# A change to a kernel

A Trainium2 kernel in raw Bass. Each change is traced through the code before it is run; then its result is given, and at the end why.

## The inputs

From the reference program:

~~~python
D_MODEL = 1024
BATCH = 1
SEQ = 256
DEPTH = 2
F32 = jnp.float32
EPS = 1e-6
MEM_LEN = 256
MAX_POS_OFFSET = 1024
SSM_WIDTH = 512
SSM_GROUP = 16
SSM_GROUPS = SSM_WIDTH // SSM_GROUP
SSM_STATE = 64
DT_MIN = 1e-3
DT_MAX = 1e-1
ATT_HEAD_DIM = 64
ATT_SLOTS = 4
DIL_PAIRS = ((128, 1), (512, 4), (2048, 16))
N_DIL = len(DIL_PAIRS)
ATT_HEADS = ATT_SLOTS * N_DIL
ATT_WIDTH = ATT_HEADS * ATT_HEAD_DIM
ATT_OUT = ATT_SLOTS * ATT_HEAD_DIM
BLOCK = 128
ROPE_THETA = 10000.0
X_HEADS = 4
X_HEAD_DIM = 128
X_WIDTH = X_HEADS * X_HEAD_DIM
N_BRANCH = 3
IN_COLS = SSM_WIDTH + 3 * ATT_WIDTH + X_WIDTH + N_BRANCH * D_MODEL
D_FF = 2816
N_EXPERTS = 8
TOP_K = 2
D_FF_EXPERT = 3584
N_DENSE = (DEPTH + 1) // 2
N_MOE = DEPTH // 2
kernel_name = 'hybrid_s5_dilated_memory_moe_block'
~~~

The reference program's inputs, by name, type and shape:

~~~text
x: float32 [1, 256, 1024]
mem: float32 [1, 256, 1024]
positions: int32 [1, 256]
norm_mix: float32 [2, 1024]
w_in: float32 [2, 1024, 6400]
ssm_a_re: float32 [2, 32, 64]
ssm_a_im: float32 [2, 32, 64]
ssm_log_dt: float32 [2, 32]
ssm_b_re: float32 [2, 32, 64, 16]
ssm_b_im: float32 [2, 32, 64, 16]
ssm_c_re: float32 [2, 32, 16, 64]
ssm_c_im: float32 [2, 32, 16, 64]
ssm_d: float32 [2, 512]
ssm_w_glu: float32 [2, 512, 1024]
w_ssm_out: float32 [2, 512, 1024]
att_q_norm: float32 [2, 64]
att_k_norm: float32 [2, 64]
w_att_out: float32 [2, 256, 1024]
norm_mem: float32 [2, 1024]
w_mem_kv: float32 [2, 1024, 1024]
mem_q_norm: float32 [2, 128]
mem_k_norm: float32 [2, 128]
w_mem_out: float32 [2, 512, 1024]
w_o: float32 [2, 1024, 1024]
norm_ffn: float32 [2, 1024]
ffn_w_gate: float32 [1, 1024, 2816]
ffn_w_up: float32 [1, 1024, 2816]
ffn_w_down: float32 [1, 2816, 1024]
moe_w_router: float32 [1, 1024, 8]
moe_w_gate: float32 [1, 8, 1024, 3584]
moe_w_up: float32 [1, 8, 1024, 3584]
moe_w_down: float32 [1, 8, 3584, 1024]
~~~

## The kernel

This version passes the check below. Parts that the changes do not touch are left out, as marked.

~~~python
import math
from contextlib import ExitStack
import numpy as np
import concourse.bass as bass
from concourse import mybir
F32 = mybir.dt.float32
F32R = mybir.dt.float32r
I32 = mybir.dt.int32
ALU = mybir.AluOpType
ACT = mybir.ActivationFunctionType
AX = mybir.AxisListType
P = 128
BANK = 512
# ... lines 14 to 21 left out
def decoder_trunk(nc, x_in, mem_in, positions, norm_mix, w_in, a_re, a_im, log_dt, b_re, b_im,
                  c_re, c_im, ssm_d, w_glu, w_ssm_out, g_q, g_k, w_att_out, norm_mem, w_mem_kv,
                  g_mq, g_mk, w_mem_out, w_o, norm_ffn, ffn_gate, ffn_up, ffn_down, router,
                  moe_gate, moe_up, moe_down, out, dbg=None):
    _, SEQ, D = x_in.shape
    MEM = mem_in.shape[1]
    L = norm_mix.shape[0]
    C = SEQ // P
    KD = D // P
    COLS = w_in.shape[2]
    GROUPS, STATE = a_re.shape[1:]
# ... lines 33 to 38 left out
    HD = g_q.shape[1]
# ... lines 40 to 44 left out
    AW = HEADS * HD
# ... lines 46 to 50 left out
    NE = router.shape[2]
    FE = moe_gate.shape[3]
    assert SEQ == MEM == 2 * P and 2 * STATE == P and L == 2 and HD == 64 and XD == P
    TILE = 2048
    KT = TILE // BANK
# ... lines 56 to 60 left out
    NF = FF // 256
    FFN_TILES = 3 * NF
# ... lines 63 to 68 stand in the diff
    DOWN_TILES = FE // 2 // (2 * P)
    assert BLOCK <= BANK and 2 * DOWN_TILES * 2 * P == FE and WIDE == 2 * DOWN_TILES * P
    assert COLS == IN_FULL * BANK + 256 and FF % 256 == 0 and FE % BANK == 0 and NF % 2 == 1
# ... lines 72 to 74 left out
    def sem(name):
        if name not in sems:
            sems[name] = ctx.enter_context(nc.semaphore(name))
        return sems[name]
    def buffers(stack):
        return lambda name, shape, dt=F32: stack.enter_context(nc.sbuf_tensor(name, shape, dt))
    with ctx:
        sb = buffers(ctx)
        ps = ctx.enter_context(nc.psum_tensor("ps", [P, 8, BANK], F32))
        def renamed(name, shape, dt):
            with ExitStack() as place:
                return place.enter_context(nc.sbuf_tensor(name, shape, dt))
# ... lines 87 to 96 left out
        gates = renamed("gates", [P, 3, BLOCK], F32)
        xT_hi = sb("xT_hi", [P, KD, SEQ], F32R)
        ring_lo = renamed("ring_lo", [P, R, TILE], F32R)
        with ExitStack() as idle_ring:
            aT_last = buffers(idle_ring)("aT_last", [P, 2, BANK], F32R)
            h_lo = buffers(idle_ring)("h_lo", [P, C, D], F32R)
            xe = buffers(idle_ring)("xe", [P, KD, 2 * P])
        last_hi, last_lo = aT_last[:, 0], aT_last[:, 1]
        ring = sb("ring", [P, R, TILE])
        ident = sb("ident", [P, P])
        ones = sb("ones", [P, P])
        before = sb("before", [P, P])
        ramp_i = sb("ramp_i", [P, SEQ], I32)
        ramp = sb("ramp", [P, SEQ])
# ... lines 111 to 123 left out
        with ExitStack() as idle_memory:
            gain_row = buffers(idle_memory)("gain_row", [P, D])
            taken = buffers(idle_memory)("taken", [P, D])
# ... lines 127 to 199 left out
        fb = buffers(ffn)
# ... lines 201 to 213 left out
        slot_ramp = fb("slot_ramp", [P, P])
        routes = fb("routes", [P, C, NE, 4], F32R)
# ... lines 216 to 220 left out
        row_i = fb("row_i", [P, 2, 2], I32)
        slot_gate = fb("slot_gate", [P, 2, 2])
        last_dispT = fb("last_dispT", [P, 2, C * P], F32R)
        acts = renamed("acts", [P, 3, BLOCK], F32)
        xe_hi = fb("xe_hi", [P, KD, P], F32R)
        xe_lo = fb("xe_lo", [P, KD, P], F32R)
        y_rows = renamed("y_rows", [P, D], F32)
        y_hi = fb("y_hi", [P, D], F32R)
        y_part = renamed("y_part", [P, D], F32)
        y_lo = fb("y_lo", [P, D], F32R)
        disp_plain = renamed("disp_plain", [P, C, 2, P], F32)
        disp = fb("disp", [P, C, 2, P], F32R)
        dispT = fb("dispT", [P, C * P], F32R)
        lg = fb("lg", [P, C, NE])
        cmp_ = fb("cmp", [P, 2, C, NE, NE])
        tie = fb("tie", [P, NE, NE])
        sel = fb("sel", [P, C, NE], F32R)
        rank = fb("rank", [P, C, NE])
        gate = fb("gate", [P, C, NE])
# ... lines 240 to 246 stand in the diff
        rows = nc.dram_tensor("rows", [SEQ + P, D], F32).ap()
        def by_rows(t):
# ... lines 249 to 253 left out
        def hidden_place(n):
            if KD <= n < KD + RD:
                r = (n - KD + 2) % RD
                return ring_d[:, r, 0:WIDE], (full_d[r], 16 * EARLIER[r])
            m = n if n < KD else n - RD
# ... lines 259 to 271 stand in the diff
            return 0 if h == 1 else h // 4 + 1 if h % 4 == 2 and h < HALVES - 2 else None
        def activations(h):
            return aT if h < HALVES - 1 else aT_end
        def by_quarters(t):
            return t.rearrange("p (b i j) -> p i b j", i=4, j=GROUP)
# ... lines 277 to 281 left out
        def spread(a, axis, n):
            a = a.unsqueeze(axis)
            shape = list(a.shape)
            shape[axis] = n
            return a.to_broadcast(shape)
# ... lines 287 to 291 left out
        ADD_BY_ROWS = ((0, 0), (0, 1), (1, 0), (1, 1))
        ADD_BY_HALVES = ((0, 0), (1, 0), (0, 1), (1, 1))
# ... lines 294 to 301 left out
        memory = (xT_hi, mem_lo)
# ... lines 303 to 425 left out
        def _(sp):
# ... lines 427 to 442 left out
            for g, n in ((ssm_d, L * KS), (g_mq, L), (g_mk, L)):
                sp.dma_start(par_rows[o:o + n, :], g.rearrange("l (k p) -> (l k) p", p=P)).then_inc(sem("par_loaded"), 16)
# ... lines 445 to 448 left out
            sp.dma_start(x[:], x_in[0].rearrange("(c p) d -> p c d", p=P)).then_inc(sem("x_loaded"), 16)
            load(2, mix_tiles(0)[2])
            sp.dma_start(pos_i[:], positions.rearrange("o (c p) -> p (o c)", p=P)).then_inc(sem("pos_loaded"), 16)
            for l in range(L):
# ... lines 453 to 455 left out
                if l == 0:
                    n0 = MIX_TILES
                    def load_pair(n, f, half, shift=0):
                        rows = slice(half * KT * P, (half + 1) * KT * P)
                        gate, up = (w[0][rows, bass.ds(f * 256, 256)].rearrange("(k p) n -> p k n", p=P)
                                    for w in (ffn_gate, ffn_up))
                        v = load(n, gate, shift, KT, slice(0, 256))
                        sp.dma_start(v[:, :, 256:BANK], up).then_inc(up_full[n % R], 16)
# ... lines 464 to 470 left out
                    with sp.Fori(2, NF) as f:
                        load_pair(n0 + 5, f, 0, f - 2)
                        load_pair(n0 + 6, f, 1, f - 2)
                        load(n0 + 7, down_tile(f - 1), f - 2)
                    load(n0 + 3 * NF - 1, down_tile(NF - 1))
# ... lines 476 to 481 stand in the diff
                    sp.wait_ge(sem("hidden_tiles_used"), before_ + 1 + (0 if before_ < KD else RD))
                elif n == RH - 1:
                    sp.wait_ge(sem("logits_done"), 1)
                elif n == KD:
                    sp.wait_ge(sem("merged_ready"), 2 * L)
                    sp.wait_ge(sem("mixer_hi_ready"), 2 * L * MIX_TILES)
# ... lines 488 to 495 stand in the diff
                if n >= RD:
                    sp.wait_ge(sem("down_tiles_used"), n - RD + 1)
# ... lines 498 to 510 stand in the diff
                    load_downs(t - 1, 0)
                    for n in range(2 * KD * t + KD, 2 * KD * (t + 1)):
                        load_hidden(n)
                    load_downs(t - 1, 1)
            for part in range(2):
                load_downs(HALVES - 1, part)
            def load_e(p, e, src):
                sp.wait_ge(sem("lo_ready"), FFN_TILES + MOE_TILES * e + p - RM + 1)
                v = expert_tile(p).rearrange("p (k n) -> p k n", n=src.shape[2])
                sp.dma_start(v, src).then_inc(full_h[p % RM], 16)
            def moe_src(e, f, i):
                w = (moe_gate, moe_gate, moe_up, moe_up)[i]
                src = w[0].rearrange("e k n -> (e k) n")[
                    bass.ds(e * D + (i % 2) * KT * P, KT * P), bass.ds(f * BANK, BANK)]
                return src.rearrange("(k p) n -> p k n", p=P)
            def moe_down_src(e, f, i):
                src = moe_down[0].rearrange("e k n -> (e k) n")[
# ... lines 528 to 544 left out
            sp.wait_ge(sem("routed"), 1)
# ... lines 546 to 556 left out
        def _(pool):
            built = sem("pool_chain")
            n = [0]
            def chain(ins):
                n[0] += 1
                ins.then_inc(built, 1)
                pool.wait_ge(built, n[0])
# ... lines 564 to 574 left out
            def second_input(l):
# ... lines 576 to 591 left out
                for r, (p, q, op) in enumerate(((g_re, g_im, ALU.subtract), (g_im, g_re, ALU.add))):
                    nc.gpsimd.tensor_tensor(u, b_raw[:, 0], p, ALU.mult)
                    chain(nc.gpsimd.tensor_tensor(w, b_raw[:, 1], q, ALU.mult))
                    for g in range(2):
                        rows = slice(g * STATE, (g + 1) * STATE)
# ... lines 597 to 652 left out
            for l in range(L):
# ... lines 654 to 659 left out
                for v in range(NV):
# ... lines 661 to 667 left out
                    if v == 3 and l == 0:
                        pool.wait_ge(sem("qk_squared"), 1)
                        chain(nc.gpsimd.tensor_scalar(flat(rqk), flat(rqk), 1.0 / HD, EPS, ALU.mult, ALU.add))
                        for heads, done in ((slice(0, HEADS), "q_rs"), (slice(HEADS, 2 * HEADS), "qk_rs")):
                            nc.gpsimd.tensor_tensor(rqk2[:, :, heads], rqk[:, :, heads],
                                                    half_neg[:, 0:C * HEADS].rearrange("p (c h) -> p c h", c=C),
                                                    ALU.pow).then_inc(sem(done), 1)
# ... lines 675 to 681 left out
                    nc.gpsimd.tensor_tensor(w[:, :, 1, :], wc[:, :, 1, :], wp[:, :, 0, :], ALU.add).then_inc(
# ... lines 683 to 688 left out
                rsqrt_mean(rs[:, 2:2 + C], ss[:, 2:2 + C], D, (sem("x_squared"), 2 * l + 2), sem("x_rs"))
# ... lines 690 to 695 left out
            def expert_rows():
                pool.wait_ge(sem("memT_scaled"), 1)
                pool.dma_start(gain_row[:], norm_ffn[1:2, :].to_broadcast([P, D])).then_inc(sem("gain_row_loaded"), 16)
# ... lines 699 to 702 left out
                nc.gpsimd.tensor_scalar(spare_row[:], token[:, 0:1], float(SEQ), None, ALU.add)
                nc.gpsimd.tensor_copy(routes[:, :, :, 0], spread(token[:], 2, NE))
                nc.gpsimd.tensor_copy(routes[:, :, :, 1], ones[:, 0:C * NE].rearrange("p (c e) -> p c e", c=C)).then_inc(
# ... lines 706 to 712 stand in the diff
                    chain(nc.gpsimd.tensor_tensor(row_of[:], row_of[:], spare_row[:].to_broadcast([P, 2]), ALU.mult))
                    chain(nc.gpsimd.tensor_tensor(row_of[:], row_of[:], v[:, :, 0], ALU.add))
                    if pair > 1:
                        pool.wait_ge(sem("rows_added"), 16 * 2 * (pair - 1))
                    chain(nc.gpsimd.tensor_copy(row_i[:, pair % 2], row_of[:]))
# ... lines 718 to 741 stand in the diff
            expert_rows()
        @block.tensor
        def _(pe):
# ... lines 745 to 772 left out
            def part(n, i, tiles, lhs, k_tile, width=BANK, between=None):
# ... lines 774 to 814 left out
            def mixer(l):
# ... lines 816 to 954 left out
                def scores(u):
# ... lines 956 to 963 left out
                    for g in (0, 2, 1):
                        hd = g * SLOTS + s
                        o = head_row(g, s)
                        bank, col = 4 + score_column(c, g) // BANK, score_column(c, g) % BANK
# ... lines 968 to 1156 left out
            def experts():
# ... lines 1158 to 1234 left out
                def slot_rows(pair):
# ... lines 1236 to 1241 left out
                    for i in range(2):
                        for c in range(C):
                            last = nc.tensor.matmul(ps[:, 3, 4 * i:4 * i + 4], disp[:, c, i, :],
                                                    routes[:, c, 2 * pair + i, :], start=c == 0, stop=c == C - 1,
                                                    skip_group_check=True)
                    last.then_inc(sem("slot_values_done"), 1)
                def taken_transposes(e, part):
                    pe.wait_ge(sem("rows_taken"), 16 * (e - 1))
# ... lines 1250 to 1257 stand in the diff
                def columns_product(h, banks):
                    e, own = h // 2, h // 2 % 2 * P
                    for k in range(KD):
# ... lines 1261 to 1264 left out
                        elif h > 2 and h % 2 == 0 and k % KT == 0:
                            pe.wait_ge(sem("xe_taken"), 2 * (e - 2) + k // KT + 1)
# ... lines 1267 to 1273 stand in the diff
                                                        xe[:, k, own + GROUP * g:own + GROUP * (g + 1)],
                                                        w[:, i], start=k == 0, stop=k == KD - 1,
                                                        skip_group_check=True)
                        last.then_inc(sem("hidden_tiles_used"), 1)
                def gate_columns(h):
                    if h == 1:
                        pe.wait_ge(sem("gates_ready"), 1)
# ... lines 1281 to 1283 left out
                def up_columns(h):
                    if h > 0:
                        pe.wait_ge(sem("gates_ready"), h + 1)
                    columns_product(h, 4 if h == 0 else 0)
                def down_columns(h, part):
                    e = h // 2
                    pe.wait_ge(sem("aT_ready"), h + 1)
                    if h % 2 == 0 and part == 0 and e > 0:
                        pe.wait_ge(sem("y_taken"), e)
                    for i in ((0, 1, 2), (3, 4, 5, 6))[part]:
                        n = down_tiles[0]
                        down_tiles[0] += 1
# ... lines 1296 to 1302 stand in the diff
                                                        activations(h)[:, 2 * i + odd, GROUP * g:GROUP * (g + 1)],
                                                        w[:, odd, half * BANK:(half + 1) * BANK],
                                                        start=first and (only or odd == 0),
                                                        stop=end and (only or odd == 1), skip_group_check=True)
# ... lines 1307 to 1315 left out
                def last_combine():
                    pe.wait_ge(sem("dispatchT_ready"), 1)
                    for c, half in ADD_BY_HALVES:
# ... lines 1319 to 1326 left out
                        nc.tensor.matmul(o, t, y_lo[:, d], start=False, stop=True).then_inc(sem("combined"), 1)
# ... lines 1328 to 1402 left out
                def one_pass(pair0):
                    gather(pair0, 0)
                    gather(pair0, 1, 4)
                    gate_first(2 * pair0 - NE)
                    with pe.Fori(0, NE // 2 - 1) as p:
                        expert(p + pair0, 0, False)
                        expert(p + pair0, 1, False)
                    expert(NE // 2 - 1 + pair0, 0, False)
                    expert(NE // 2 - 1 + pair0, 1, True)
                first_pass()
                pe.wait_ge(sem("routed"), 1)
# ... lines 1414 to 1423 left out
        def _(act):
            emptied = [0]
            cols = [0]
# ... lines 1427 to 1451 left out
            def take_columns(dst, swapped=None):
                act.wait_ge(sem("columns_done"), cols[0] + 1)
                pair, width = 2 * (cols[0] % 2), dst.shape[2]
                for c in range(C):
                    moves = [(dst[:, c, :], ps[:, pair + c, 0:width])]
                    if swapped is not None:
                        rest, four = ((o, o + width // 2) for o in (width // 2 - swapped, swapped))
                        moves = [(dst[:, c, rest[0]:rest[1]], ps[:, pair + c, rest[0]:rest[1]])]
                        put, own = (t.rearrange("p (i h d) -> p i h d", h=2, d=HD) for t in (
# ... lines 1461 to 1854 left out
            def experts():
# ... lines 1856 to 1859 left out
                nc.scalar.activation(ones_r[:], ones[:], ACT.Copy).then_inc(sem("places_operands_ready"), 1)
# ... lines 1861 to 1875 left out
                for c in range(C):
                    nc.scalar.activation(h_hi[:, c, :], x[:, c, :], ACT.Copy, scale=rs[:, 2 + c:3 + c]).then_inc(
# ... lines 1878 to 1882 left out
                def gathered_high(pair, odd, half):
                    k = slice(half * KT, (half + 1) * KT)
                    act.wait_ge(sem("xe_scaled"), 2 * gathers_before(pair) + 1 + half)
                    nc.scalar.activation(xe_hi[:, k], xe[:, k, odd * P:(odd + 1) * P], ACT.Copy).then_inc(
                        sem("xe_hi_ready"), 1)
                def gate_silu(h):
                    act.wait_ge(sem("hidden_tiles_used"), 2 * KD * h + KD)
                    if h == 0:
# ... lines 1891 to 1902 stand in the diff
                    if pair > 1:
                        act.wait_ge(sem("slots_ready"), pair - 1)
                    nc.scalar.activation(slot_values[:, pair % 2].rearrange("p i v -> p (i v)"), ps[:, 3, 0:8],
                                         ACT.Copy).then_inc(sem("slot_values_taken"), 1)
                def last_rows():
                    act.wait_ge(sem("dispatchT_done"), 1)
                    nc.scalar.activation(flat(last_dispT), ps[:, 2, :], ACT.Copy).then_inc(sem("dispatchT_ready"), 1)
# ... lines 1910 to 1917 stand in the diff
                        if slots_at(h) is not None:
                            take_slots(slots_at(h))
# ... lines 1920 to 1922 left out
                def expert(pair, odd, last_one):
# ... lines 1924 to 1928 left out
                    def silu(a, gate_done):
                        act.wait_ge(sem("split_used"), gate_done)
                        act.wait_ge(sem("act_ready"), a)
                        nc.scalar.activation(gate_act[:], ps[:, 0, :], ACT.Silu).then_inc(sem("silu_done"), 1)
                    def act_hi(a, down_done, dst=aT_hi):
                        act.wait_ge(sem("actT_done"), a)
                        act.wait_ge(sem("split_used"), down_done)
                        nc.scalar.activation(dst[:, 0:BANK], ps[:, 2, :], ACT.Copy).then_inc(sem("aT_hi_ready"), 1)
# ... lines 1937 to 1967 left out
                def one_pass(pair0):
                    base = 2 * pair0 - NE
                    for i in range(3):
                        split(i, base)
                    for half in range(2):
                        gathered_high(pair0, 0, half)
                    for p in range(NE // 2):
                        expert(p + pair0, 0, False)
                        expert(p + pair0, 1, p == NE // 2 - 1)
                first_pass()
                act.wait_ge(sem("routed"), 1)
# ... lines 1979 to 1987 left out
        def _(dve):
            done = sem("vector_chain")
            n = [0]
            V = nc.vector
            def chain(ins):
                n[0] += 1
                ins.then_inc(done, 1)
                dve.wait_ge(done, n[0])
# ... lines 1996 to 2104 left out
            def state_matrices(l):
# ... lines 2106 to 2113 left out
                for r, (p, q, op) in enumerate(((f_re, f_im, ALU.subtract), (f_im, f_re, ALU.add))):
                    V.tensor_tensor(b_tmp, b_raw[:, 0], p, ALU.mult)
                    chain(V.tensor_tensor(b_tmp2, b_raw[:, 1], q, ALU.mult))
                    for g in range(2):
                        rows = slice(g * STATE, (g + 1) * STATE)
# ... lines 2119 to 2122 left out
            def even(t):
# ... lines 2124 to 2222 left out
            def attention_inputs(l):
# ... lines 2224 to 2228 left out
                def rotate(i, rows=range(C)):
                    dve.wait_ge(sem("columns_used"), COL_TILES * l + 2 + (3, 4)[i])
                    some = slice(rows[0], rows[-1] + 1)
                    own = z[:, :, Q0 + i * AW:Q0 + (i + 1) * AW]
# ... lines 2233 to 2331 left out
            cols = [0]
            def gate_of(b, half):
                return z[:, :, GATE0 + b * D + half * BANK:GATE0 + b * D + (half + 1) * BANK]
            def gated(b, half):
# ... lines 2336 to 2338 left out
                dst = merged[:, :, half * BANK:(half + 1) * BANK] if b == 0 else g
# ... lines 2340 to 2475 left out
            def route():
# ... lines 2477 to 2485 left out
                mine = spread(lg[:], 3, NE)
                other = spread(lg[:], 2, NE)
# ... lines 2488 to 2498 left out
                V.tensor_tensor(lg[:], lg[:], spread(rstat[:, 0:2], 2, NE), ALU.subtract).then_inc(
                    sem("logits_ready"), 1)
                normed_rows_low(0)
                dve.wait_ge(sem("places_done"), 1)
# ... lines 2503 to 2513 stand in the diff
                V.scalar_tensor_tensor(out=h_lo[:, c, :], in0=x[:, c, :], scalar=rs[:, 2 + c:3 + c],
                                       in1=h_hi[:, c, :].bitcast(F32), op0=ALU.mult, op1=ALU.subtract).then_inc(
                                           sem("h_ready"), 1)
            def route_weights():
                dve.wait_ge(sem("routes_exp"), 1)
                chain(V.tensor_tensor(gate[:], lg[:], sel[:].bitcast(F32), ALU.mult))
# ... lines 2520 to 2534 stand in the diff
                    k = slice(half * KT, (half + 1) * KT)
                    dve.wait_ge(sem("gathered"), 2 * gathers_before(pair) + 1 + half)
                    V.tensor_tensor(xe[:, k], ps[:, bank:bank + 2, :].rearrange("p b (k t) -> p (b k) t", t=2 * P),
                                    spread(gains[:, 2, 1, k], 2, 2 * P), ALU.mult).then_inc(sem("xe_scaled"), 1)
                def gathered_low(e, odd, half):
                    k = slice(half * KT, (half + 1) * KT)
                    dve.wait_ge(sem("xe_hi_ready"), 2 * e + 1 + half)
                    V.tensor_tensor(xe_lo[:, k], xe[:, k, odd * P:(odd + 1) * P], xe_hi[:, k].bitcast(F32),
# ... lines 2543 to 2570 stand in the diff
                        dve.wait_ge(sem("rows_added"), 16 * e)
                    third = slice(2 * GROUP, 3 * GROUP)
                    for half in range(2):
# ... lines 2574 to 2581 stand in the diff
                            for g in range(2):
                                q = down_quarter(1, g, 0)
                                last = V.tensor_copy(y_rows[GROUP * g:GROUP * (g + 1), o],
                                                     ps[GROUP * q:GROUP * (q + 1), 5, :])
# ... lines 2586 to 2638 stand in the diff
                    ci = combines_before(2 * pair + odd)
                    a0 = NF + NFE * e
# ... lines 2641 to 2674 left out
                    if last_one:
                        rest = slice(BANK, D)
                        dve.wait_ge(sem("y_half_hi_ready"), e // NE + 2)
                        V.tensor_tensor(y_lo[:, 0:BANK], y[:, 0:BANK], y_hi[:, 0:BANK].bitcast(F32),
                                        ALU.subtract).then_inc(sem("y_half_ready"), 1)
                    dve.wait_ge(sem("y_hi_ready"), ci + 1)
                    V.tensor_tensor(y_lo[:, rest], y[:, rest], y_hi[:, rest].bitcast(F32),
                                    ALU.subtract).then_inc(sem("y_ready"), 1)
# ... lines 2683 to 2686 left out
                def one_pass(pair0):
                    base = 2 * pair0 - NE
                    dispatch(0)
                    for i in range(3):
                        split(i, base)
                    for half in range(2):
                        scale_gathered(pair0, half, 6 - 2 * half)
                        gathered_low(base, 0, half)
                    expert(0, pair0, 0, True, False)
                    expert(1, pair0, 1, False, False)
                    with dve.Fori(1, NE // 2 - 1) as p:
                        expert(2 * p, p + pair0, 0, False, False)
                        expert(2 * p + 1, p + pair0, 1, False, False)
                    expert(NE - 2, NE // 2 - 1 + pair0, 0, False, False)
                    expert(NE - 1, NE // 2 - 1 + pair0, 1, False, True)
                first_pass()
                dve.wait_ge(sem("routed"), 1)
# ... lines 2704 to 2712 stand in the diff
                ssm_setup(l)
                ssm(l)
# ... lines 2715 to 2724 left out
def kernel(**inputs):
# ... lines 2726 to 2731 left out
    for name in _INS:
        a = _np.ascontiguousarray(inputs[name])
        arrays[f"in_{name}"] = a
        args.append(nc.dram_tensor(f"in_{name}", a.shape, _mybir.dt.from_np(a.dtype), kind="ExternalInput").ap())
    shape = inputs["x"].shape
    args.append(nc.dram_tensor("out", shape, _mybir.dt.float32, kind="ExternalOutput").ap())
# ... lines 2738 to 2740 left out
~~~

## The check

Each version is built for the chip and then run in the instruction-level simulator with its race detector on. The run must end, and the outputs must be finite and agree with the reference within bounds. A version can fail by a data race, a semaphore race, a deadlock, NaN or inf, wrong values, a read of memory that it has not written, or a refusal by the build. The simulator fills memory that was never written with NaN and refuses most reads of bytes that still belong to an earlier tile.

## Change 1, to the kernel above

~~~diff
--- before.py
+++ after.py
@@ -63,6 +63,8 @@
     NFE = FE // BANK
     MOE_TILES = 6 * NFE
     CAP, GROUP = 3 * 32, 32
+    FIXED, SHORT = 2, 2
+    SORTED = NE - FIXED
     HALVES, BLOCK = 2 * NE, FE // 8
     WIDE = 4 * BLOCK
     RH, RD = KD, 7
@@ -240,7 +242,14 @@
         slot_of = fb("slot_of", [P, C, NE + 1])
         rstat = fb("rstat", [P, 8])
         most = fb("most", [P, 1], I32)
-        last_ramps = fb("last_ramps", [P, 2, P])
+        counts = fb("counts", [P, NE])
+        place = fb("place", [P, SORTED])
+        at_place = fb("at_place", [P, SORTED, SORTED])
+        order = fb("order", [P, SORTED])
+        order_i = fb("order_i", [P, SORTED], I32)
+        slot_at = fb("slot_at", [P, C, NE])
+        gate_at = fb("gate_at", [P, C, NE])
+        spill = fb("spill", [P, NE])
         ffn.close()
         TURNS = MOE_TILES // RM
         sums = nc.dram_tensor("sums", [SEQ + P, D], F32).ap()
@@ -259,13 +268,22 @@
             return hidden_tile(m % RH), (full_h[m % RH], 16 * (m // RH + 1))
         def hidden_tile(k):
             return ring_h[:, k, :] if k < RH - 1 else hT[:].rearrange("p k t -> p (k t)")[:, 0:WIDE]
+        def down_rounds(e):
+            return DOWN_ROUNDS if groups(e) == 3 else SHORT_ROUNDS
         def down_quarter(n, group, odd):
             return (3, 1)[n] if odd and group == 2 else (group + 2 * n) % 4
+        SHORT_ROUNDS = tuple(tuple((odd, half, g) for half in range(2) for g in range(2)) for odd in range(2))
         DOWN_ROUNDS = (((0, 0, 0), (0, 0, 1), (0, 0, 2), (0, 1, 1)),
                        ((0, 1, 2), (1, 0, 1), (0, 1, 0), (1, 0, 2)),
                        ((1, 0, 0), (1, 1, 2), (1, 1, 0), (1, 1, 1)))
         def taken_blocks(part):
             return range(part * KT, (part + 1) * KT)
+        def groups(e):
+            return 3 if e < NE - SHORT else 2
+        def slots(e):
+            return GROUP * groups(e)
+        def last_rows_of(half):
+            return slice(2 * GROUP * half, 2 * GROUP * (half + 1))
         def rows_at(h):
             return (h // 2 + 1, h % 2) if 2 <= h < HALVES - 2 else None
         def slots_at(h):
@@ -476,6 +494,11 @@
             sp.dma_start(rt[:], router[0].rearrange("(k p) e -> p k e", p=P)).then_inc(sem("router_loaded"), 16)
             sp.wait_ge(sem("slot_used"), L * (UNITS + 2))
             sp.wait_ge(sem("probsT_ready"), L * UNITS)
+            experts_at = list(range(FIXED))
+            def load_order():
+                sp.wait_ge(sem("routed"), 1)
+                for i in range(SORTED):
+                    experts_at.append(sp.value_load(order_i[0:1, i:i + 1], min_val=0, max_val=NE - 1))
             def load_hidden(n):
                 if n >= KD + RD:
                     before_ = n - RD - RH
@@ -488,8 +511,11 @@
                 elif n == KD + RD - 2:
                     sp.wait_ge(sem("columns_done"), COL_TILES * L)
                 t, k = n // (2 * KD), n % KD
-                w = (moe_gate, moe_up)[n // KD % 2]
-                src = w[0][t // 2, k * P:(k + 1) * P, t % 2 * WIDE:(t % 2 + 1) * WIDE]
+                w, cols = (moe_gate, moe_up)[n // KD % 2], slice(t % 2 * WIDE, (t % 2 + 1) * WIDE)
+                if t // 2 < FIXED:
+                    src = w[0][t // 2, k * P:(k + 1) * P, cols]
+                else:
+                    src = w[0].rearrange("e k n -> (e k) n")[bass.ds(experts_at[t // 2] * D + k * P, P), cols]
                 place, arrived = hidden_place(n)
                 sp.dma_start(place, src).then_inc(arrived[0], 16)
             def load_down(n):
@@ -498,13 +524,19 @@
                 else:
                     sp.wait_ge(sem("hidden_tiles_used"), KD + (n - 2) % RD + 1)
                 e, i = n // (2 * DOWN_TILES), n % (2 * DOWN_TILES)
-                src = moe_down[0][e, i * 2 * P:(i + 1) * 2 * P, :].rearrange("(k p) n -> p k n", p=P)
+                if e < FIXED:
+                    src = moe_down[0][e, i * 2 * P:(i + 1) * 2 * P, :]
+                else:
+                    src = moe_down[0].rearrange("e k n -> (e k) n")[bass.ds(experts_at[e] * FE + i * 2 * P, 2 * P), :]
+                src = src.rearrange("(k p) n -> p k n", p=P)
                 sp.dma_start(ring_d[:, n % RD, :].rearrange("p (k n) -> p k n", n=D), src).then_inc(full_d[n % RD], 16)
             def load_downs(h, part):
                 for i in ((0, 1, 2), (3, 4, 5, 6))[part]:
                     load_down(DOWN_TILES * h + i)
             FIRST_LOADS = (*range(KD - 1), *range(KD, KD + RD - 2), KD - 1, *range(KD + RD - 2, 2 * KD))
             for t in range(HALVES):
+                if t == 2 * FIXED:
+                    load_order()
                 for n in FIRST_LOADS if t == 0 else range(2 * KD * t, 2 * KD * t + KD):
                     load_hidden(n)
                 if t >= 1:
@@ -706,7 +738,7 @@
                     sem("route_rows_ready"), 1)
                 pool.dma_start(by_rows(sums[0:SEQ]), x[:]).then_inc(sem("rows_stored"), 16)
                 pool.dma_start(sums[SEQ:SEQ + P], x[:, 0, :]).then_inc(sem("rows_stored"), 16)
-                def slots(pair):
+                def slot_indices(pair):
                     pool.wait_ge(sem("slot_values_taken"), pair + 1)
                     v = slot_values[:, pair % 2]
                     chain(nc.gpsimd.tensor_scalar(row_of[:], v[:, :, 1], -1.0, 1.0, ALU.mult, ALU.add))
@@ -718,24 +750,24 @@
                     nc.gpsimd.tensor_tensor(slot_gate[:, pair % 2], v[:, :, 2], v[:, :, 3], ALU.add).then_inc(
                         sem("slots_ready"), 1)
                 def row_index(e):
-                    return bass.IndirectOffsetOnAxis(row_i[0:CAP, e // 2 % 2, e % 2:e % 2 + 1], 0)
+                    return bass.IndirectOffsetOnAxis(row_i[0:slots(e), e // 2 % 2, e % 2:e % 2 + 1], 0)
                 pool.wait_ge(sem("rows_normed"), 1)
                 pool.dma_start(by_rows(rows[0:SEQ]), normed[:]).then_inc(sem("rows_stored"), 16)
                 pool.dma_start(rows[SEQ:SEQ + P], normed[:, 0, :]).then_inc(sem("rows_stored"), 16)
-                slots(0)
+                slot_indices(0)
                 pool.wait_ge(sem("rows_stored"), 16 * 4)
                 for e in range(NE):
                     if e % 2 == 1 and e < NE - 1:
-                        slots(e // 2 + 1)
+                        slot_indices(e // 2 + 1)
                     if 1 <= e < NE - 1:
                         if e > 1:
                             pool.wait_ge(sem("rows_transposed"), 2 * (e - 1))
-                        pool.indirect_dma_start(taken[0:CAP], None, rows, row_index(e + 1)).then_inc(sem("rows_taken"), 16)
+                        pool.indirect_dma_start(taken[0:slots(e + 1)], None, rows, row_index(e + 1)).then_inc(sem("rows_taken"), 16)
                     if e > 0:
                         pool.wait_ge(sem("rows_ready"), e)
                         if e > 1:
                             pool.wait_ge(sem("rows_added"), 16 * (e - 1))
-                        pool.indirect_dma_start(sums, row_index(e - 1), y_rows[0:CAP], None, compute_op=ALU.add).then_inc(
+                        pool.indirect_dma_start(sums, row_index(e - 1), y_rows[0:slots(e - 1)], None, compute_op=ALU.add).then_inc(
                             sem("rows_added"), 16)
                 pool.wait_ge(sem("rows_added"), 16 * (NE - 1))
                 pool.dma_start(x[:], by_rows(sums[0:SEQ])).then_inc(sem("x_summed"), 16)
@@ -1250,8 +1282,9 @@
                     if e > 2:
                         pe.wait_ge(sem("xe_taken"), 2 * (e - 3) + part + 1)
                     for i, k in enumerate(taken_blocks(part)):
-                        last = nc.tensor.transpose(ps[:, 6 + part, i * CAP:(i + 1) * CAP], taken[0:CAP, k * P:(k + 1) * P],
-                                                   ident[0:CAP, 0:CAP])
+                        last = nc.tensor.transpose(ps[:, 6 + part, i * CAP:i * CAP + slots(e)],
+                                                   taken[0:slots(e), k * P:(k + 1) * P],
+                                                   ident[0:slots(e), 0:slots(e)])
                     last.then_inc(sem("rows_transposed"), 1)
                 hidden_tiles = [0]
                 down_tiles = [0]
@@ -1267,7 +1300,7 @@
                         place, arrived = hidden_place(n)
                         pe.wait_ge(*arrived)
                         w = by_quarters(place)
-                        for g in range(3):
+                        for g in range(groups(e)):
                             for i in range(4):
                                 last = nc.tensor.matmul(ps[GROUP * i:GROUP * (i + 1), banks + g, 0:BLOCK].rearrange(
                                                             "p (b j) -> p b j", j=GROUP),
@@ -1296,7 +1329,7 @@
                         first, end = n % (2 * DOWN_TILES) == 0, n % (2 * DOWN_TILES) == 2 * DOWN_TILES - 1
                         pe.wait_ge(full_d[n % RD], 16 * (EARLIER[n % RD] + n // RD + 1))
                         w = ring_d[:, n % RD, :].rearrange("p (k n) -> p k n", n=D)
-                        for round_ in DOWN_ROUNDS:
+                        for round_ in down_rounds(e):
                             for q, (odd, half, g) in enumerate(round_):
                                 only = g == 2
                                 last = nc.tensor.matmul(ps[GROUP * q:GROUP * (q + 1), 4 + half, :],
@@ -1891,12 +1924,13 @@
                         act.wait_ge(sem("rows_stored"), 16 * 4)
                     else:
                         act.wait_ge(sem("products_ready"), h)
-                    nc.scalar.activation(gates[:], ps[:, 0:3, 0:BLOCK], ACT.Silu).then_inc(sem("gates_ready"), 1)
+                    n = groups(h // 2)
+                    nc.scalar.activation(gates[:, 0:n], ps[:, 0:n, 0:BLOCK], ACT.Silu).then_inc(sem("gates_ready"), 1)
                 def take_rows(e, part):
                     act.wait_ge(sem("rows_transposed"), 2 * (e - 2) + part + 1)
                     own = e % 2 * P
-                    nc.scalar.activation(xe[:, part * KT:(part + 1) * KT, own:own + CAP],
-                                         ps[:, 6 + part, 0:KT * CAP].rearrange("p (k t) -> p k t", t=CAP),
+                    nc.scalar.activation(xe[:, part * KT:(part + 1) * KT, own:own + slots(e)],
+                                         ps[:, 6 + part, 0:KT * CAP].rearrange("p (k t) -> p k t", t=CAP)[:, :, 0:slots(e)],
                                          ACT.Copy).then_inc(sem("xe_taken"), 1)
                 def take_slots(pair):
                     act.wait_ge(sem("slot_values_done"), pair + 1)
@@ -1910,8 +1944,8 @@
                     act.wait_ge(sem("rows_added"), 16 * (NE - 1))
                     act.wait_ge(sem("down_tiles_used"), DOWN_TILES * HALVES)
                     for half, done in enumerate(("y_half_hi_ready", "y_hi_ready")):
-                        o = slice(half * BANK, (half + 1) * BANK)
-                        nc.scalar.activation(y_hi[:, o], ps[:, 4 + half, :], ACT.Copy).then_inc(sem(done), 1)
+                        o, r = slice(half * BANK, (half + 1) * BANK), last_rows_of(half)
+                        nc.scalar.activation(y_hi[r, o], ps[r, 4 + half, :], ACT.Copy).then_inc(sem(done), 1)
                 def first_pass():
                     for h in range(HALVES):
                         gate_silu(h)
@@ -2503,11 +2537,44 @@
                 chain(V.scalar_tensor_tensor(out=slot_of[:, :, 0:NE],
                                              in0=ps[:, 3, 0:C * NE].rearrange("p (c e) -> p c e", c=C), scalar=1.0,
                                              in1=sel[:].bitcast(F32), op0=ALU.add, op1=ALU.mult))
-            def busiest_expert():
+            def expert_order():
+                others = slice(FIXED, NE)
                 dve.wait_ge(sem("places_done"), 1)
-                chain(V.tensor_reduce(rstat[:, 4:5], ps[:, 3, 2 * NE:3 * NE], AX.X, ALU.max))
+                chain(V.tensor_copy(counts[:], ps[:, 3, 2 * NE:3 * NE]))
+                mine, other = spread(counts[:, others], 2, SORTED), spread(counts[:, others], 1, SORTED)
+                same, more = (cmp_[:, i, 0, 0:SORTED, 0:SORTED] for i in (1, 0))
+                V.tensor_tensor(same, other, mine, ALU.is_equal)
+                chain(V.tensor_tensor(more, other, mine, ALU.is_gt))
+                chain(V.tensor_tensor(same, same, tie[:, 0:SORTED, 0:SORTED], ALU.mult))
+                chain(V.tensor_tensor(more, more, same, ALU.add))
+                chain(V.tensor_reduce(place[:], more, AX.X, ALU.add))
+                chain(V.tensor_tensor(at_place[:], spread(place[:], 1, SORTED), spread(ramp[:, 0:SORTED], 2, SORTED),
+                                      ALU.is_equal))
+                def by_place(dst, values):
+                    chain(V.tensor_tensor(same, at_place[:], spread(values, 1, SORTED), ALU.mult))
+                    chain(V.tensor_reduce(dst, same, AX.X, ALU.add))
+                by_place(order[:], ramp[:, others])
+                chain(V.tensor_copy(order_i[:], order[:]))
+                by_place(order[:], counts[:, others])
+                V.tensor_scalar(order[:, SORTED - SHORT:SORTED], order[:, SORTED - SHORT:SORTED], float(GROUP), None, ALU.add)
+                chain(V.tensor_reduce(rstat[:, 4:5], counts[:], AX.X, ALU.max))
+                chain(V.tensor_reduce(rstat[:, 6:7], order[:, SORTED - SHORT:SORTED], AX.X, ALU.max))
+                chain(V.tensor_tensor(rstat[:, 4:5], rstat[:, 4:5], rstat[:, 6:7], ALU.max))
                 V.tensor_copy(most[:], rstat[:, 4:5]).then_inc(sem("routed"), 1)
                 V.memset(rstat[:, 5:6], 0.0).then_inc(sem("added"), 1)
+                V.memset(spill[:], float(CAP))
+                chain(V.tensor_copy(slot_at[:, :, 0:FIXED], slot_of[:, :, 0:FIXED]))
+                V.tensor_scalar(spill[:, others], place[:], float(SORTED - SHORT), -float(GROUP), ALU.is_ge, ALU.mult)
+                for c in range(C):
+                    by_place(slot_at[:, c, others], slot_of[:, c, others])
+                chain(V.tensor_scalar(spill[:, others], spill[:, others], float(CAP), None, ALU.add))
+            def gates_by_place():
+                others = slice(FIXED, NE)
+                same = cmp_[:, 1, 0, 0:SORTED, 0:SORTED]
+                chain(V.tensor_copy(gate_at[:, :, 0:FIXED], gate[:, :, 0:FIXED]))
+                for c in range(C):
+                    chain(V.tensor_tensor(same, at_place[:], spread(gate[:, c, others], 1, SORTED), ALU.mult))
+                    chain(V.tensor_reduce(gate_at[:, c, others], same, AX.X, ALU.add))
             def normed_rows_low(c):
                 dve.wait_ge(sem("x_rs"), 2 * L)
                 dve.wait_ge(sem("h_hi_ready"), c + 1)
@@ -2520,15 +2587,16 @@
                 chain(V.tensor_reduce(rstat[:, 2:4], gate[:], AX.X, ALU.add))
                 chain(V.reciprocal(rstat[:, 2:4], rstat[:, 2:4]))
                 chain(V.tensor_tensor(gate[:], gate[:], spread(rstat[:, 2:4], 2, NE), ALU.mult))
-                chain(V.tensor_copy(routes[:, :, :, 2], gate[:]))
-                V.tensor_tensor(routes[:, :, :, 3], gate[:], routes[:, :, :, 2].bitcast(F32), ALU.subtract).then_inc(
+                gates_by_place()
+                chain(V.tensor_copy(routes[:, :, :, 2], gate_at[:]))
+                V.tensor_tensor(routes[:, :, :, 3], gate_at[:], routes[:, :, :, 2].bitcast(F32), ALU.subtract).then_inc(
                     sem("routes_ready"), 1)
             def experts():
                 route()
-                def dispatch(e):
+                def dispatch(e, of=slot_of):
                     for i in range(2):
                         for c in range(C):
-                            last = V.tensor_scalar(disp[:, c, i, :], slot_ramp[:], slot_of[:, c, bass.ds(e + i, 1)],
+                            last = V.tensor_scalar(disp[:, c, i, :], slot_ramp[:], of[:, c, bass.ds(e + i, 1)],
                                                    None, ALU.is_equal)
                     last.then_inc(sem("dispatch_ready"), 1)
                 def scale_gathered(pair, half, bank=6):
@@ -2543,28 +2611,29 @@
                                     ALU.subtract).then_inc(sem("xe_ready"), 1)
                 def split(p, e):
                     lo_part(expert_tile(p), FFN_TILES + p, MOE_TILES * e)
-                def add_rows(e_here, e, order=ADD_BY_ROWS):
+                def add_rows(e_here, e, order=ADD_BY_ROWS, by=gate):
                     ci = combines_before(e)
                     dve.wait_ge(sem("added"), 4 * ci + 1)
                     for i, (c, half) in enumerate(order):
                         o = slice(half * BANK, (half + 1) * BANK)
                         dve.wait_ge(sem("combined"), 4 * ci + i + 1)
                         V.scalar_tensor_tensor(x[:, c, o], ps[:, ADD_BANKS[2 * c + half], :],
-                                               gate[:, c, bass.ds(e_here, 1)], x[:, c, o], ALU.mult,
+                                               by[:, c, bass.ds(e_here, 1)], x[:, c, o], ALU.mult,
                                                ALU.add).then_inc(sem("added"), 1)
                 def product(h):
                     dve.wait_ge(sem("hidden_tiles_used"), 2 * KD * (h + 1))
                     dve.wait_ge(sem("gates_ready"), h + 1)
                     bank = 4 if h == 0 else 0
-                    V.tensor_tensor(acts[:], ps[:, bank:bank + 3, 0:BLOCK], gates[:], ALU.mult).then_inc(
+                    n = groups(h // 2)
+                    V.tensor_tensor(acts[:, 0:n], ps[:, bank:bank + n, 0:BLOCK], gates[:, 0:n], ALU.mult).then_inc(
                         sem("products_ready"), 1)
                     dve.wait_ge(sem("products_ready"), h + 1)
                     if h == HALVES - 1:
                         dve.wait_ge(sem("rows_transposed"), 2 * (NE - 2))
                     elif h > 0:
                         dve.wait_ge(sem("down_tiles_used"), DOWN_TILES * h)
-                    V.transpose(activations(h)[:].rearrange("p b (g s) -> p g b s", g=3),
-                                acts[:].rearrange("p g (b j) -> p g b j", j=GROUP)).then_inc(sem("aT_ready"), 1)
+                    V.transpose(activations(h)[:].rearrange("p b (g s) -> p g b s", g=3)[:, 0:n],
+                                acts[:, 0:n].rearrange("p g (b j) -> p g b j", j=GROUP)).then_inc(sem("aT_ready"), 1)
                 def expert_rows(e):
                     dve.wait_ge(sem("down_tiles_used"), 2 * DOWN_TILES * (e + 1))
                     if e > 0:
@@ -2574,8 +2643,9 @@
                         o = slice(half * BANK, (half + 1) * BANK)
                         even, odd = (slice(GROUP * q, GROUP * (q + 1)) for q in (
                             down_quarter(half, 2, 0), down_quarter(half, 2, 1)))
-                        chain(V.tensor_copy(y_part[even, o], ps[odd, 4 + half, :]))
-                        last = V.tensor_tensor(y_rows[third, o], ps[even, 4 + half, :], y_part[even, o], ALU.add)
+                        if groups(e) == 3:
+                            chain(V.tensor_copy(y_part[even, o], ps[odd, 4 + half, :]))
+                            last = V.tensor_tensor(y_rows[third, o], ps[even, 4 + half, :], y_part[even, o], ALU.add)
                         if half == 0:
                             last = V.tensor_copy(y_rows[0:2 * GROUP, o], ps[0:2 * GROUP, 4, :])
                         else:
@@ -2586,53 +2656,54 @@
                     last.then_inc(sem("y_taken"), 1)
                     dve.wait_ge(sem("y_taken"), e + 1)
                     dve.wait_ge(sem("slots_ready"), e // 2 + 1)
-                    V.tensor_scalar(y_rows[0:CAP], y_rows[0:CAP], slot_gate[0:CAP, e // 2 % 2, e % 2:e % 2 + 1], None,
+                    r = slice(0, slots(e))
+                    V.tensor_scalar(y_rows[r], y_rows[r], slot_gate[r, e // 2 % 2, e % 2:e % 2 + 1], None,
                                     ALU.mult).then_inc(sem("rows_ready"), 1)
-                def ramps_of_last():
-                    V.tensor_copy(last_ramps[:, 0, 0:CAP], slot_ramp[:, 0:CAP])
-                    V.tensor_copy(last_ramps[:, 0, CAP:P], slot_ramp[:, 2 * GROUP:CAP])
-                    V.tensor_copy(last_ramps[:, 1, 2 * GROUP:P], slot_ramp[:, 0:2 * GROUP])
-                    for q in range(2):
-                        last = V.tensor_copy(last_ramps[:, 1, GROUP * q:GROUP * (q + 1)], slot_ramp[:, 2 * GROUP:CAP])
-                    chain(last)
+                def clear_last_rows():
+                    dve.wait_ge(sem("rows_added"), 16 * (NE - 1))
+                    for y in (y_rows, y_part):
+                        for half in range(2):
+                            V.memset(y[last_rows_of(1 - half), half * BANK:(half + 1) * BANK], 0.0)
                 def last_dispatch():
                     dve.wait_ge(sem("slot_values_done"), NE // 2)
                     for half in range(2):
                         for c in range(C):
-                            last = V.tensor_scalar(disp_plain[:, c, half, :], last_ramps[:, half, :],
-                                                   slot_of[:, c, NE - 1:NE], None, ALU.is_equal)
+                            V.memset(disp_plain[:, c, half, last_rows_of(1 - half)], 0.0)
+                            last = V.tensor_scalar(disp_plain[:, c, half, last_rows_of(half)], slot_ramp[:, 0:2 * GROUP],
+                                                   slot_at[:, c, NE - 1:NE], None, ALU.is_equal)
                     last.then_inc(sem("dispatch_ready"), 1)
                 def last_rows():
                     y = ps[:, 4:6, :].rearrange("p b n -> p (b n)")
                     for half, (high, low) in enumerate((("y_half_hi_ready", "y_half_ready"), ("y_hi_ready", "y_ready"))):
                         o = slice(half * BANK, (half + 1) * BANK)
+                        r = last_rows_of(half)
                         dve.wait_ge(sem(high), 1)
-                        V.tensor_tensor(y_lo[:, o], y[:, o], y_hi[:, o].bitcast(F32), ALU.subtract).then_inc(sem(low), 1)
+                        V.tensor_tensor(y_lo[r, o], y[r, o], y_hi[r, o].bitcast(F32), ALU.subtract).then_inc(sem(low), 1)
                     dve.wait_ge(sem("x_summed"), 16)
-                    add_rows(NE - 1, NE - 1, ADD_BY_HALVES)
+                    add_rows(NE - 1, NE - 1, ADD_BY_HALVES, gate_at)
                 def first_pass():
                     dispatch(0)
                     normed_rows_low(1)
-                    busiest_expert()
                     for half in range(2):
                         scale_gathered(0, half, 6 - 2 * half)
-                    route_weights()
                     dve.wait_ge(sem("gain_row_loaded"), 16)
                     for c in range(C):
                         last = V.scalar_tensor_tensor(out=normed[:, c, :], in0=x[:, c, :], scalar=rs[:, 2 + c:3 + c],
                                                       in1=gain_row[:], op0=ALU.mult, op1=ALU.mult)
                     last.then_inc(sem("rows_normed"), 1)
-                    ramps_of_last()
+                    expert_order()
+                    route_weights()
                     for h in range(HALVES):
                         e, odd = h // 2, h % 2
                         if odd == 0 and e % 2 == 1 and e < NE - 1:
                             dve.wait_ge(sem("slot_values_done"), e // 2 + 1)
-                            dispatch(e + 1)
+                            dispatch(e + 1, slot_at)
                         if h == HALVES - 2:
                             last_dispatch()
                         product(h)
                         if odd == 0 and e > 0:
                             expert_rows(e - 1)
+                    clear_last_rows()
                     last_rows()
                 def expert(e_here, pair, odd, first_one, last_one):
                     e = 2 * pair + odd - NE
@@ -2704,9 +2775,10 @@
                 busiest = dve.value_load(most[0:1, 0:1])
                 with dve.If(busiest > CAP):
                     dve.wait_ge(sem("stored"), 16 * 2)
-                    for again, below in enumerate((CAP, P)):
-                        chain(V.tensor_scalar(slot_of[:], slot_of[:], float(below), None, ALU.subtract))
-                        one_pass(NE // 2 * (again + 1))
+                    chain(V.tensor_tensor(slot_of[:, :, 0:NE], slot_of[:, :, 0:NE], spread(spill[:], 1, C), ALU.subtract))
+                    one_pass(NE // 2)
+                    chain(V.tensor_scalar(slot_of[:], slot_of[:], float(P), None, ALU.subtract))
+                    one_pass(NE)
             constants()
             setup()
             for l in range(L):
~~~

### Trace

1. Hunks in order.
- Constants: `FIXED, SHORT = 2, 2`, `SORTED = 6`.
- New fp32/int32 buffers `counts`, `place`, `at_place`, `order`, `order_i`, `slot_at`, `gate_at`, `spill`; `last_ramps` goes.
- Helpers: `groups(e)` is 3 for e < 6, else 2; `slots(e)` is 96 or 64; `SHORT_ROUNDS`; `last_rows_of(half)` is 0:64 or 64:128.
- SP: `load_order` waits on `routed` and loads six registers; hidden and down loads for experts 2..7 use `bass.ds`.
- Pool: rename; gathers and scatters cover `slots(e)` rows of `row_i`, `taken`, `y_rows`.
- PE: transposes into banks 6, 7, column matmuls and down rounds shrink for e = 6, 7.
- ACT: `gates`, `xe` and the final `y_hi` copy narrow.
- DVE: `expert_order`, `gates_by_place`, `dispatch(of=)`, `add_rows(by=)`, narrower `product` and `expert_rows`, `clear_last_rows`, new `last_dispatch`, moved calls in `first_pass`, `spill` subtraction.

2. Space. Added bytes per partition: 32 + 24 + 144 + 24 + 24 + 64 + 64 + 32 = 408; `last_ramps` freed 2·128·4 = 1024. The total shrinks.

3. Does the later `routed` close a cycle? SP waits for it at t = 4, after issuing all loads for t < 4. DVE increments it in `expert_order`, which needs `places_done`, `gathered` (through `scale_gathered`) and `gain_row_loaded`; none depends on loads of t ≥ 4. `route_weights` now comes after `rows_normed`; Pool's `slot_indices(0)` waits on `slot_values_taken`, which hangs on routes, and ACT's h = 0 silu waits on `rows_stored` ≥ 64, whose DMAs are issued before `slot_indices(0)`. DVE reaches `routes_ready` without needing `gates_ready`. No cycle in the printed lines.

4. Bank 3. `expert_order` now reads `ps[:, 3, 16:24]` later. PE's `slot_rows(0)` writes `ps[:, 3, 0:8]` and reads `routes`, whose columns 2, 3 come from `route_weights`, after the chained `counts` copy. The wait of `slot_rows` lies in lines 1236 to 1241, left out; since it must cover `routes_ready`, the order holds if it is that wait. Other users of bank 3 during the gather are not printed.

5. Chains in `expert_order`. `same` and `more` are written back to back, the chain on the second waits for it; DVE's queue is strict FIFO. `order_i` is chained before `routed` is incremented, and SP reads it only after `sp.wait_ge(sem("routed"), 1)`. The unchained `tensor_scalar` on `order[:, 4:6]` is followed by a chained reduce of `counts`, then read. `V.memset(spill[:], ...)` is followed by a chained copy before `spill[:, others]` is rewritten, and the `by_place` chains precede its reread. `cmp_`, `tie`, `ramp` were written earlier under their own names. `slot_at` and `gate_at` are fully written: columns 0:2 by copy, 2:8 by `by_place`.

6. Values. `place` counts experts with more tokens, ties broken by `tie`, a permutation of 0..5 if `tie` is a strict triangle as in the token ranking. Positions 6, 7 hold the two smallest counts of the six sorted experts; `most` becomes max(count, short count + 32), so `busiest > 96` catches a short count above 64. `spill` is 64 for `place >= 4`, else 96, by original expert, matching `slot_of`. `dispatch(2/4/6, slot_at)` and `routes` use position order, as do SP's `experts_at`; `dispatch(0)` covers the fixed pair.

7. `SHORT_ROUNDS`: round odd has q = 0..3 as (half 0, g 0), (0, 1), (1, 0), (1, 1). Half 0 lands on partitions 0:64 of bank 4, half 1 on 64:128 of bank 5. `start=first and odd == 0` opens each bank × quadrant once, `stop` on odd 1. `down_quarter(1, g, 0)` gives 2, 3, so `expert_rows(6)` copies the right quadrants into `y_rows[0:64]`; `last` is still set when the g == 2 branch is skipped. `last_rows_of` matches the same partitions for expert 7. `down_tiles_used` and `hidden_tiles_used` keep one increment per tile.

8. Narrowed hidden path. For h ≥ 12, PE writes banks 0:2, ACT reads `ps[:, 0:2]`, DVE reads `gates[:, 0:2]` and writes groups 0, 1 of `activations(h)`; down matmuls read only g < 2. `take_rows` writes `xe[..., own:own + 64]` and matmuls read `own + 32g`, g < 2. Transposes write columns i·96 to i·96 + 64, which the sliced view reads. Consistent.

9. `last_dispatch`. The memset and `tensor_scalar` write disjoint column halves of `disp_plain[:, c, half]`, together all 128, after `slot_values_done` ≥ 4, which follows PE's last `disp` read. The increment sits on the last instruction in FIFO order. Every byte is written under the name `disp_plain`.

10. Names of the y buffers. `y_rows = renamed(...)` is released at once and `y_hi = fb(...)` allocated next with the same shape, so they share bytes; likewise `y_part` and `y_lo`. In the first pass `expert_rows` writes `y_rows` and `y_part`. Before the change, ACT wrote `y_hi[:, o]` and DVE `y_lo[:, o]` on all 128 partitions, so all bytes passed to the new names before `last_combine`.

11. After the change ACT writes only `y_hi[0:64, 0:512]` and `y_hi[64:128, 512:1024]`, DVE the same parts of `y_lo`. The other two parts are zeroed by `clear_last_rows` with `for y in (y_rows, y_part)`: `y_rows[64:128, 0:512]`, `y_rows[0:64, 512:1024]`, and the same on `y_part`. Those bytes hold zeros but were last written under `y_rows` and `y_part`.

12. Who reads them? The unchanged line `nc.tensor.matmul(o, t, y_lo[:, d], start=False, stop=True)` in `last_combine` reads all 128 partitions of `y_lo`. With `ADD_BY_HALVES`, the first step (c 0, half 0) reads `y_lo[64:128, 0:512]`, never written as `y_lo` in this pass: `one_pass` runs only after `first_pass`. The matching `y_hi` matmul is in lines 1319 to 1326, left out. The simulator refuses most reads of bytes that still belong to an earlier tile; here they belong to `y_part`. The contrast is in the kernel itself: ACT reads PSUM and writes `last_dispT` whole under its own name before PE uses it. This read fails on every schedule.

13. Ordering of the memsets, in case the naming were accepted. They follow `rows_added` ≥ 112, so the scatter of expert 6 from `y_rows` has landed. They are disjoint from ACT's writes, and precede in DVE's FIFO the `tensor_tensor` that increments `y_half_ready`. PE's waits on those semaphores are left out; a `y_hi` matmul waiting only on ACT's `y_half_hi_ready` would race with the memset, a possible fault only. `y_part` was last touched by DVE in `expert_rows(5)`, many chains earlier.

14. Build. SP holds six loaded registers, plus address expressions; the Trainium skill does not say how many registers SP has. Indirect DMAs with 64 rows and engine operands starting at partition 64 with 64 partitions are quadrant aligned.

15. Weighing. Routing, PSUM groups and semaphore counts hold together. The certain fault is PE's read in `last_combine` of `y_lo` partitions (and probably `y_hi`) whose bytes were last written as `y_part` and `y_rows`. The race of step 13 and a register refusal at build are possible but rest on unseen lines. The forecast is a refused read of another tile's bytes at the final combine of the first pass.

Verdict before the run: it reads memory that it has not written, or goes out of bounds (chance of passing: 17 in 100).

### Result

The version read memory that it had not written, or went out of bounds.

~~~text
RuntimeError: Attempt to read data for sbuf tensor y_hi (id: 118) accessed memory that's potentially conflicting with
  - y_rows (line 88, 
~~~

## Trying a fix

Steps 11 and 12 found this fault: the message's tensor is `y_hi` (id 118), its conflicting owner `y_rows`, named at line 88, and the text is cut there. Zeros must be written as `y_hi` and `y_lo`, each by the engine that fills and signals that buffer, closing step 13 too.

~~~diff
--- before.py
+++ after.py
@@ -1946,4 +1946,7 @@
                     for half, done in enumerate(("y_half_hi_ready", "y_hi_ready")):
                         o, r = slice(half * BANK, (half + 1) * BANK), last_rows_of(half)
+                        rest = last_rows_of(1 - half)
+                        nc.scalar.activation(y_hi[rest, o].rearrange("p (k n) -> p k n", n=P),
+                                             spread(ones[rest, :], 1, KT), ACT.Copy, scale=0.0)
                         nc.scalar.activation(y_hi[r, o], ps[r, 4 + half, :], ACT.Copy).then_inc(sem(done), 1)
                 def first_pass():
@@ -2662,7 +2665,8 @@
                 def clear_last_rows():
                     dve.wait_ge(sem("rows_added"), 16 * (NE - 1))
-                    for y in (y_rows, y_part):
-                        for half in range(2):
-                            V.memset(y[last_rows_of(1 - half), half * BANK:(half + 1) * BANK], 0.0)
+                    for half in range(2):
+                        r = last_rows_of(1 - half)
+                        V.tensor_scalar(y_lo[r, half * BANK:(half + 1) * BANK].rearrange("p (k n) -> p k n", n=P),
+                                        spread(ones[r, :], 1, KT), 0.0, None, ALU.mult)
                 def last_dispatch():
                     dve.wait_ge(sem("slot_values_done"), NE // 2)
~~~

All 128 partitions of both buffers now get written under their own names, and each zero write precedes its engine's existing increment. ACT already waits for the last scatter. `ones` is finite and persistent, and four 128-column repeats fill 512 columns. No count or space changes. The risks are an immediate zero scale, the broadcast source, and a hidden second fault in the final combine or SP registers. Chance of passing: 77 in 100.

The patched version passed the check.

The run confirms that the refused read is gone and that the whole change passes in the simulator; it was not run on a chip. Zeroing `y_hi` on ACT was tested only together with the `y_lo` zeros. "Zeros must be written [...] each by the engine" is too strong: naming alone does not need it, and the claim to close step 13 guesses at PE's left-out waits. DVE's `rows_added` wait stays, though `y_lo` is no scatter source.

## Why change 1 failed

The rule comes from the message and the check: for most reads, a buffer's bytes have to be last written under the name by which they are read. In the passing kernel ACT wrote `y_hi[:, o]` and DVE `y_lo[:, o]` on all 128 partitions, which protected the full-height reads. The message names no instruction; the reader is likely the `y_hi` matmul of `last_combine`, whose line is not printed.

The failing version already put zeros at those addresses, so as to naming only the checker objects. The patch leaves the values unchanged: as to naming, it only quiets the check.

The trace in hindsight. The forecast was right. Steps 10 to 12 decided it. Step 12 blamed the printed `y_lo` read against `y_part`; the run stopped at `y_hi`, which step 15 held only "probably". The `y_lo` refusal was never reached. Two asides of the trace are false but harmless. Step 5 says that `by_place` fills columns 2:8 of `gate_at`, but `gates_by_place` does it with its own chained pair. Step 13 puts many chains between `expert_rows(5)` and the memset of `y_part`, but `expert_rows(6)` skips its `chain` calls, so the order there comes from semaphore waits such as that on `y_taken`. Steps 4, 6 (`tie`), 12, 13 and 14 rested on left-out lines. The patched version keeps SP's six registers, bank 3's order and the routing, which settles steps 4, 6 and 14 for the build and, on this run's inputs and paths, for the simulator. It moves the `y_hi` zeros to ACT.

To carry over. When a change narrows the writes into a buffer that shares bytes with a `renamed` alias, check that every byte later read under that buffer's name, zero padding included, was last written under that same name.
